# A change to a kernel

A Trainium2 kernel in raw Bass. Each change is traced through the code before it is run; then its result is given, and at the end why.

## The inputs

From the reference program:

~~~python
D_MODEL = 1024
BATCH = 1
SEQ = 256
DEPTH = 1
N_HEADS = 8
HEAD_DIM = 64
ATTN_WIDTH = N_HEADS * HEAD_DIM
MOBA_BLOCK = 256
MOBA_TOPK = 3
MOBA_Q_CHUNK = 64
POOL_WINDOWS = (2, 4, 8, 16)
POOL_GROUPS = len(POOL_WINDOWS)
POOL_WIDTH = D_MODEL // 2
POOL_GROUP_WIDTH = POOL_WIDTH // POOL_GROUPS
N_BRANCHES = 2
IN_WIDTH = 3 * ATTN_WIDTH + POOL_WIDTH + N_BRANCHES * D_MODEL
REL_BUCKETS = 32
REL_MAX_DIST = 128
N_EXPERT_GROUPS = 4
EXPERTS_PER_GROUP = 8
N_EXPERTS = N_EXPERT_GROUPS * EXPERTS_PER_GROUP
EXPERT_TOPK = 2
D_EXPERT = D_MODEL // 2
N_MOD = 6
EPS = 1e-6
NEG_INF = -1e30
DEPTH_2 = 2
HGRN_WIDTH = D_MODEL // 4
HGRN_HEADS = HGRN_WIDTH // HEAD_DIM
HGRN_CHUNK = 64
FOURIER_WIDTH = D_MODEL // 4
FOURIER_GROUPS = FOURIER_WIDTH // HEAD_DIM
ATTN_WIDTH_2 = D_MODEL // 2
ATTN_HEADS = ATTN_WIDTH_2 // HEAD_DIM
MIX_WIDTH = HGRN_WIDTH + FOURIER_WIDTH + ATTN_WIDTH_2
DILATED_PATTERNS = ((128, 1), (512, 4), (2048, 16))
ROPE_THETA = 10000.0
D_FF = 4 * D_MODEL
def setup_inputs(seed=0):
    out = dict(first_inputs(seed))
    for name, value in second_inputs(seed + 1).items():
        if name != "x":
            out[name + "_2"] = value
    return out
def setup_inputs(seed=0):
    import zlib
    import numpy as np
    out = dict(_drawn_inputs(seed))
    spreads = {}
    factors = {'norm1_g': 3.507,
     'b_gate': 8.0,
     'rel_bias': 2.692,
     'b_router_group': 8.0,
     'b_router_expert': 6.841,
     'attn_norm_w_2': 3.903,
     'hgrn_lower_bounds_2': 4.699,
     'final_norm_w_2': 2.698}
    for name, (base, spread) in spreads.items():
        noise = np.random.default_rng([zlib.crc32(name.encode()), seed]).standard_normal(out[name].shape)
        drawn = base * np.exp(spread * noise) if base else spread * noise
        out[name] = jnp.asarray(drawn.astype(out[name].dtype))
    for name, factor in factors.items():
        out[name] = (out[name] * factor).astype(out[name].dtype)
    return out
~~~

## The kernel

This version passes the check below. Parts that the changes do not touch are left out, as marked.

~~~python
import concourse.bass as bass
import concourse.mybir as mybir
import numpy as np
from concourse.alu_op_type import AluOpType as ALU
F32 = mybir.dt.float32
I32 = mybir.dt.int32
ACT = mybir.ActivationFunctionType
AX = mybir.AxisListType
P = 128
D = 1024
S = 256
KC = D // P
ST = S // P
HEADS, DH = 8, 64
# ... lines 15 to 19 left out
NE = GROUPS * PER_GROUP
SLOTS = 64
# ... lines 22 to 25 left out
DEPTH2 = 2
# ... lines 27 to 33 left out
TILE = 2048
R = 12
T_ADA, T_IN, T_BRANCH, T_OUT = 24, 16, 4, 4
T_EXPERT = 6
T_LAYER = 12 + 4 + 16 + 16
N_TILES = T_ADA + T_IN + T_BRANCH + T_OUT + NE * T_EXPERT + DEPTH2 * T_LAYER
PRM = {}
# ... lines 41 to 55 left out
NB_ROW = 3 * P
def constants():
    c = np.zeros((P, N_CST), np.float32)
    pos, row = np.arange(S), np.arange(P)
# ... lines 60 to 92 left out
    for g, w in enumerate(WINDOWS):
        for t in pos:
# ... lines 95 to 97 left out
    put("pool_a", a.reshape(4, ST, P, S).transpose(2, 0, 1, 3))
    return c
def slot_constants():
# ... lines 101 to 104 left out
    return np.concatenate([tri, np.broadcast_to(places, (P, P)), np.broadcast_to(ready.astype(np.float32), (P, NE))], 1)
# ... lines 106 to 116 left out
    t[BUCKETS, ~past] = NEG
    return t
T_EXP = T_ADA + T_IN + T_BRANCH + T_OUT
# ... lines 120 to 126 stand in the diff
FIRST_SLOTS = (R + 5, R + 3, R + 2, 0, 1, 2, 3, 4, 5, AHEAD, R, R + 1, 6, 7, 8, 9, 10, R + 4, 11, KEPT)
ONCE = {19: AHEAD}
EARLY = len(FIRST_SLOTS)
LAST_HALVES = {PAIRS * 12 - 6: "last_up", PAIRS * 12 - 2: "last_down"}
def first_slots():
    rest = [n for n in range(EARLY) if n not in ONCE]
# ... lines 133 to 135 left out
    tile_of.update(zip(again, rest))
# ... lines 137 to 142 left out
def slots():
    slot, use, before, last, uses = [], [], [], {}, {}
    for t in range(N_TILES):
        n = t % R if t < T_EXP else expert_slot(t - T_EXP) if t < T_LAYERS else (t - T_LAYERS) % RL
        slot.append(n)
        use.append(uses.get(n, 0))
        before.append(last.get(n, -1))
# ... lines 150 to 156 stand in the diff
        "mix_half o_half col_a col_b x_kept last_up last_down pick_ready pickw_ready gathered x_dve gy_act gy_dve "
        "silu_done act_ready act_turned a_copied put_turned put_ready last_scattered "
        "over_ready over_filled over_diag over_cb over_cbs over_gate over_up over_silu over_mul over_a over_done over_h "
        "sig_ready forget log_in log_f keys cum_ready "
        "ex_in ex_out decay pair_half_0 pair_half_1 far_out at_ready at_sum placed o_square o_scaled hg_ready q_turned k_turned rot_b rot_a rot_ready folded "
        "last_recip last_root h_last score_max score_exp prob_ready hid_ready relu_done first_product sum_ready sum_used diff_ready x_down two_added").split()
class Count:
    def __init__(self, sem):
        self.sem, self.n = sem, 0
    def up(self, ins):
        ins.then_inc(self.sem, 1)
        self.n += 1
        return ins
class Use:
    def __init__(self, n, use, ap):
        self.n, self.use, self.ap = n, use, ap
class G:
    def __init__(self, nc, ctx, dram, out):
        self.nc, self.dram, self.out = nc, dram, out
        sem = lambda n: ctx.enter_context(nc.semaphore(n))
        self.s = {n: sem(n) for n in SEMS}
        self.slot_filled = [sem(f"slot_filled_{i}") for i in range(R + RX + 2)]
        self.bank_full = [sem(f"bank_full_{i}") for i in range(8)]
        self.bank_free = [sem(f"bank_free_{i}") for i in range(8)]
        self.step = Count(self.s["dve_step"])
# ... lines 182 to 187 left out
        self.ring = [fix(f"ring{i}", TILE) for i in range(R)]
# ... lines 189 to 197 left out
        self.posi = fix("posi", S, I32)
# ... lines 199 to 202 left out
    def area(self, name, cols, dt=F32):
# ... lines 204 to 213 left out
    def c(self, name, a=0, n=None):
        lo, hi = CST[name]
        if name == "hmask":
            return self.pool_a[:, a:a + n]
        return self.cst[:, lo + a:(lo + a + n) if n is not None else hi]
# ... lines 219 to 229 left out
    def full(self, e, *key):
        u = self.at[key]
        e.wait_ge(self.bank_full[u.n], u.use + 1)
# ... lines 233 to 235 left out
    def evac(self, e, *key):
        u = self.at[key]
        e.wait_ge(self.bank_free[u.n], u.use + 1)
    def last(self, u, ins):
        return ins.then_inc(self.bank_full[u.n], 1)
    def filled(self, e, t):
        e.wait_ge(self.slot_filled[SLOT[t]], 16 * (USE[t] + 1))
        return self.ring[SLOT[t]]
    def hand_back(self, ins):
        if self.owed:
            ins.then_inc(self.s["slots_freed"], 1)
            self.owed -= 1
        return ins
    def after(self, e):
        if self.step.n:
            e.wait_ge(self.step.sem, self.step.n)
# ... lines 252 to 254 left out
        self.add, self.causal, self.out, self.pbuf, self.ptbuf = add, causal, out, pbuf, ptbuf
# ... lines 256 to 260 left out
def memory(g):
# ... lines 262 to 305 left out
    g.none = running[:, 0:1]
# ... lines 307 to 346 left out
    g.m_all = g.area("hm", NL * 2 * S)
    g.m = [g.m_all[:, n * 2 * S:(n + 1) * 2 * S].rearrange("p (c t) -> p c t", c=2) for n in range(NL)]
    g.xw = g.m_all[:, 0:KC * S].rearrange("p (k t) -> p k t", k=KC)
    g.sq3 = g.m_all[:, KC * S:2 * KC * S].rearrange("p (k t) -> p k t", k=KC)
    g.prob = [g.m_all[:, h * 2 * S:(h + 1) * 2 * S] for h in range(4)]
    g.prob_t = [g.m_all[:, (4 + h) * 2 * S:(5 + h) * 2 * S] for h in range(4)]
# ... lines 353 to 357 left out
    g.tmp4 = g.mix[:, 4:8, :]
    g.inv1, g.inv12, g.r1 = g.cum[:, 0, :], g.cum[:, 1, :], g.uT[:, 0, :]
    g.V = g.cum[:, 0:2, :]
# ... lines 361 to 372 stand in the diff
    g.one_a = g.AL[:, 768:768 + P]
def first_attention(g):
    def add(hd, qt):
# ... lines 376 to 382 left out
    def first_score(e):
        e.wait_ge(g.s["bias_in"], 32)
# ... lines 385 to 395 left out
def layer_tile(l, j):
    return T_LAYERS + l * T_LAYER + j
ADA_TILES = [ada_tile(n) for n in FRONT] + [ada_tile(n) for n in range(8, T_ADA)]
OTHER_TILES = [t for t in range(T_EXP) if t not in ADA_TILES]
def slot_free(sp, g, t):
    old = BEFORE[t]
    if old < 0:
# ... lines 403 to 410 left out
        elif SLOT[t] == R + 4:
            sp.wait_ge(g.s["ada_placed"], 12)
        elif SLOT[t] == KEPT:
            sp.wait_ge(g.s["x_kept"], 16)
            sp.wait_ge(g.s["squares"], SQUARES[1] + KC)
        else:
            sp.wait_ge(g.s["mixed1"], KC)
        return
    if old in ADA_TILES:
        sp.wait_ge(g.s["ada_freed"], ADA_TILES.index(old) + 1)
    elif old < T_EXP:
        sp.wait_ge(g.s["slots_freed"], OTHER_TILES.index(old) + 1)
    elif T_EXP <= old < T_LAYERS:
        n = old - T_EXP
        sp.wait_ge(g.s["col_b" if n % 2 else "col_a"], n // 2 + 1)
    else:
        sp.wait_ge(g.s["slots_freed"], len(OTHER_TILES) + old - T_LAYERS + 1)
def sp_program(sp, g):
    w = g.dram["weights"]
    sp.dma_start(g.x_t[:, :], g.dram["x"]).then_inc(g.s["x_in"], 16)
    for t in [*range(T_EXP), *(T_EXP + n for n in FIRST_TILES)]:
        if SLOT[t] == KEPT:
            sp.wait_ge(g.s["h_scaled"], 2 * KC)
            sp.dma_start(g.dram["x_kept"], g.x_t[:, :]).then_inc(g.s["x_kept"], 16)
        slot_free(sp, g, t)
        sp.dma_start(g.ring[SLOT[t]][:, :], w[t]).then_inc(g.slot_filled[SLOT[t]], 16)
    for n in range(EARLY, PAIRS * 12, 2):
        halved = LAST_HALVES.get(n)
        first = slice(0, D if halved else TILE)
        for t in (T_EXP + n, T_EXP + n + 1):
            slot_free(sp, g, t)
            sp.dma_start(g.ring[SLOT[t]][:, first], w[t][:, first]).then_inc(g.slot_filled[SLOT[t]], 16)
        if halved:
            for t in (T_EXP + n, T_EXP + n + 1):
                sp.dma_start(g.ring[SLOT[t]][:, D:], w[t][:, D:]).then_inc(g.s[halved], 16)
    n = max(t for t in range(T_EXP, T_LAYERS) if SLOT[t] == KEPT) - T_EXP
    sp.wait_ge(g.s["col_b" if n % 2 else "col_a"], n // 2 + 1)
    sp.dma_start(g.x_t[:, :], g.dram["x_kept"]).then_inc(g.s["x_kept"], 16)
    sp.wait_ge(g.s["most_known"], 1)
    most = sp.value_load(g.most[0:1, 0:1])
    with sp.If(most > CAP):
        with sp.Fori(0, PAIRS) as i:
            for ex in range(2):
                sp.wait_ge(g.s["over_done"], i * 2 + (ex + 1))
                for n in range(T_EXPERT):
                    t = T_EXP + 4 * (n // 2) + 2 * (n % 2) + ex
                    sp.dma_start(g.ring[n][:, :], w[bass.ds(i * 12 + t, 1)].rearrange("a p f -> (a p) f")).then_inc(g.s["over_filled"], 16)
# ... lines 458 to 464 stand in the diff
ADDED = {0: 1, 1: 2, 3: 3, 4: 4, 5: 5, 6: 6}
def pe_norm_added(e, g, n):
    sq = g.sq2 if n else g.sq
# ... lines 468 to 470 left out
    for k in range(last + 1):
        ins = e.matmul(u.ap[:, 0:S], g.c("ones"), sq[:, k, :], start=k == 0, stop=k == last)
    g.last(u, ins)
def pe_norm_last(e, g):
    u = g.take(e, ("ss", 6))
    for k in (0, KC - 2, KC - 1):
# ... lines 477 to 480 left out
        ins = e.matmul(u.ap[:, 0:S], g.c("ones"), g.sq2[:, k, :], start=k == 0, stop=k == KC - 1)
    g.last(u, ins)
def pe_norm_two(e, g):
    u = g.take(e, ("ss", 2))
    for n, sq in enumerate((g.sq2, g.sq3)):
        e.wait_ge(g.s["two_added"], n + 1)
        ins = e.matmul(u.ap[:, n * S:(n + 1) * S], g.c("ones"), sq[:, 0, :], start=True, stop=True)
# ... lines 488 to 494 left out
        ins = e.matmul(u.ap[:, 0:S], w[:, k * width + j * P:k * width + (j + 1) * P], acts[:, k, :], start=k == 0, stop=k == kc - 1)
# ... lines 496 to 554 left out
def pe_ada_pair(e, g, m, bank=None):
# ... lines 556 to 560 left out
    else:
        e.wait_ge(g.s["ada_freed"], 2 * m + 2)
    stat, acc = (g.select, g.acc_pair[0]) if m < 4 else (g.c("ones", 0, 32), g.acc_pair[m % 2])
    for q in range(4):
        ins = e.matmul(u.ap[32 * q:32 * q + 32, 0:P].rearrange("p (n t i) -> p n t i", n=2, t=2), stat, acc[:, :, :, q, :], start=True, stop=True)
        if q == 0 and m < 4:
            ins.then_inc(g.s["ada_freed"], 2)
# ... lines 568 to 570 left out
def ada_turned(e, g, m):
    g.full(e, "ada", m)
    if m < 4:
        e.wait_ge(g.s["ada_freed"], 2 * m + 2)
# ... lines 575 to 581 stand in the diff
def pe_first(e, g, A):
    pe_unread(e, g, 10)
    g.cycle, g.turn = range(6), 0
# ... lines 585 to 602 left out
    def sums(m):
# ... lines 604 to 608 left out
    sums(0)
# ... lines 610 to 613 left out
    sums(1)
# ... lines 615 to 619 left out
    sums(2)
# ... lines 621 to 625 left out
    sums(3)
# ... lines 627 to 634 left out
    e.wait_ge(g.s["tab_in"], 48)
    g.last(u, e.matmul(u.ap[0:HEADS, 0:NB_ROW], g.rb[0:BUCKETS, 0:HEADS], g.tab[0:BUCKETS, :], start=True, stop=True))
    for j in range(4):
        w = g.filled(e, in_tile(4 + j))
        pe_tokens(e, g, ("vu", j), w, g.h, ready)
# ... lines 640 to 646 stand in the diff
        w = g.filled(e, in_tile(8 + j))
        for jj in range(2):
            pe_chunk(e, g, ("gate", 2 * j + jj), w, jj, 256, KC, g.h, ready)
# ... lines 650 to 653 left out
    for gr in range(4):
        u = g.take(e, ("dif", gr))
        g.evac(e, "vu", 3, 1)
        e.wait_ge(g.s["pool_in"], 16)
# ... lines 658 to 664 left out
    g.last(u, e.matmul(u.ap[:, 0:36], g.c("ones"), g.shift_sum, start=True, stop=True))
# ... lines 666 to 694 left out
        ins = e.matmul(u.ap[:, 0:36], g.xs[:, k, tt * P:(tt + 1) * P], g.p("w_router", k * 36, 36), start=k == 0, stop=k == KC - 1)
# ... lines 696 to 704 left out
        ins = e.transpose(u.ap[:, j * P:(j + 1) * P], g.xs[:, k, tt * P:(tt + 1) * P], g.c("ident"))
    g.last(u, ins)
def pe_keep_busy(e, g, n):
    u = g.take(e, ("unread",), 6)
    e.wait_ge(g.s["h_scaled"], 2 * KC)
    four = g.c("ones").unsqueeze(1).to_broadcast([P, 4, P])
    for i in range(n):
        ins = e.matmul(u.ap[:, 0:512].rearrange("p (n t) -> p n t", n=4), g.c("ones"), four, start=True, stop=True)
    g.last(u, ins)
def pe_route(e, g):
# ... lines 715 to 720 left out
    for tt in range(ST):
        ins = e.matmul(u.ap[:, tt:tt + 1], g.sq[:, 0, tt * P:(tt + 1) * P], g.c("ones", 0, 1), start=tt == 0, stop=True, skip_group_check=True)
# ... lines 723 to 727 left out
    tri, ones = g.slot_cst[:, 0:P], g.c("ones")
    u = g.take(e, ("rank",), 2)
    e.wait_ge(g.s["slots_in"], 16)
# ... lines 731 to 737 stand in the diff
    u = g.take(e, ("count",), 3)
    for n, (a, b) in enumerate(((g.before_0, g.before_1), (g.through_0, g.through_1))):
        e.matmul(u.ap[:, n * NE:(n + 1) * NE], ones, a, start=True, stop=False)
        ins = e.matmul(u.ap[:, n * NE:(n + 1) * NE], ones, b, start=False, stop=True)
# ... lines 742 to 749 left out
def pe_columns(e, g, tile, bank, blocks, stat, first, last, at=None):
    halved = LAST_HALVES.get(tile - T_EXP)
    pair = [g.filled(e, tile + ex) for ex in range(2)]
    for m in at or range(blocks):
        if halved and m == 2:
            e.wait_ge(g.s[halved], 32)
        for ex in range(2):
            ins = e.matmul(g.bank[bank][ex * SLOTS:(ex + 1) * SLOTS, :], stat(m, ex),
                           pair[ex][:, m * 512:(m + 1) * 512], start=first and m == 0, stop=last and m == blocks - 1)
            if m == blocks - 1:
                ins.then_inc(g.s["col_b" if ex else "col_a"], 1)
def pe_scatter(e, g, p, half, at=range(4)):
    gy, put = g.gy, g.put
    e.wait_ge(g.s["gy_dve" if half else "gy_act"], p + 1)
    for oc in range(4 * half + at[0], 4 * half + at[-1] + 1):
        ins = e.matmul(g.bank[4 + oc // 2][:, (oc % 2) * S:(oc % 2 + 1) * S], gy[:, oc * P:(oc + 1) * P], put[:, :],
                       start=p == oc % 2 == 0, stop=False, skip_group_check=True)
        if p == PAIRS - 1 and oc % 2 == 1:
            ins.then_inc(g.s["last_scattered"], 1)
def pe_experts(e, g):
# ... lines 770 to 814 left out
    for half in range(2):
        e.wait_ge(s["act_ready"], PAIRS + half)
# ... lines 817 to 821 left out
    e.wait_ge(s["pickw_ready"], PAIRS)
    for tt in range(ST):
        ins = e.transpose(g.bank[3 - b][:, tt * P:(tt + 1) * P], g.pickw[:, tt * P:(tt + 1) * P], g.c("ident"))
    ins.then_inc(s["put_turned"], 1)
    for half in range(2):
        e.wait_ge(s["a_copied"], PAIRS + half)
        pe_columns(e, g, tile + 8, b, EC, a, True, True, (2 * half, 2 * half + 1))
    pe_columns(e, g, tile + 10, b + 1, EC, a, True, True, (0, 1))
    e.wait_ge(s["put_ready"], PAIRS)
# ... lines 831 to 874 left out
def pe_layer(e, g, l):
# ... lines 876 to 919 left out
        ins = e.matmul(u.ap[:, c * S:(c + 1) * S], g.c("headones"), g.tmp4[:, c, :], start=True, stop=True)
# ... lines 921 to 923 left out
    for c in range(2):
        u = g.take(e, ("four", l, c))
        e.wait_ge(s["late_in"], 16)
# ... lines 927 to 948 left out
    for j in range(4):
        w = g.filled(e, layer_tile(l, 12 + j))
# ... lines 951 to 959 left out
    for j in range(2):
        w = g.filled(e, layer_tile(l, 16 + j))
        for jj in range(2):
            oc = 2 * j + jj
            pe_chunk(e, g, ("up", l, oc), w, jj, 256, KC, g.xw, raw(1))
# ... lines 965 to 967 left out
    for i in range(SEVENS):
        pe_seven(e, g, l, i)
    w = g.filled(e, layer_tile(l, 18 + SEVENS))
    e.wait_ge(s["hid_ready"], UPS * (l + 1))
    for jj in range(2):
# ... lines 973 to 980 stand in the diff
    if i < UPS:
        return ("up7", l, i), 0, 1
    mp = (i - UPS) // 4
    return ("down7", l, mp), (i - UPS) % 4, 4 if mp < 3 else 3
# ... lines 985 to 992 stand in the diff
        t1 = g.t1_last
    if b == 0:
# ... lines 995 to 997 left out
    e.wait_ge(g.s["diff_ready"], 5 * l + (1 if i < UPS else b + 2))
    def product(u, at, a, act, first):
        for k in range(4):
            ins = e.matmul(u.ap[:, at * P:(at + 1) * P], a[:, k, :], act[:, k, :], start=k == 0 and (of == 1 or (b == 0 and first)),
# ... lines 1002 to 1005 left out
    product(x, 0, a11, b11, True)
    e.wait_ge(g.s["sum_ready"], SEVENS * l + i + 1)
    product(x, 2, s2, t2, False)
    product(y, 0, s1, t1, True)
    product(y, 1, s3, t3, False)
    product(y, 2, s4, b22, False).then_inc(g.s["sum_used"], 1)
    ins = product(x, 1, a12, b21, False)
    if b == of - 1:
        g.last(x, ins)
    ins = product(y, 3, a22, t4, False)
# ... lines 1016 to 1073 left out
def pe_channels(e, g, l, c):
    u = g.take(e, ("V", l, c))
    e.wait_ge(g.s["late_in"], 16)
# ... lines 1077 to 1172 left out
def act_first(e, g, A):
# ... lines 1174 to 1176 left out
    first = PRM["b_gate"][0]
    e.dma_start(g.prm[:, 0:first], g.dram["prm"][:, 0:first]).then_inc(s["prm_in"], 16)
    e.wait_ge(s["prm_in"], 16)
    e.activation(g.cact[:, :], g.p("c"), ACT.Silu).then_inc(s["cact_ready"], 1)
    e.wait_ge(s["x_in"], 16)
# ... lines 1182 to 1186 left out
    for m in range(4):
        if m:
            act_ada_rows(e, g, 2 * m)
            act_ada_rows(e, g, 2 * m + 1)
        for k in (2 * m, 2 * m + 1):
# ... lines 1192 to 1198 stand in the diff
    e.dma_start(g.prm[:, first:], g.dram["prm"][:, first:]).then_inc(s["prm_late"], 16)
    e.dma_start(g.pool_a[:, :], g.dram["cst"][:, a0:a1]).then_inc(s["pool_in"], 16)
    for oc in range(8):
# ... lines 1202 to 1206 left out
    e.activation(g.rope[:, S:2 * S], r, ACT.Sin, scale=g.c("sign")).then_inc(s["rope_ready"], 1)
# ... lines 1208 to 1211 left out
    e.wait_ge(s["row_out"], 16)
    e.wait_ge(s["prm_late"], 16)
# ... lines 1214 to 1224 left out
    e.activation(g.small[:, 44:45], g.c("ones", 0, 1), ACT.Sqrt)
# ... lines 1226 to 1230 left out
def act_place(e, g, p):
    s = g.s
    to = {ex: g.x_s[:, :, ex * SLOTS:(ex + 1) * SLOTS] for ex in range(2)}
    if p == 0:
        e.wait_ge(s["starts_ready"], 1)
        first = e.value_load(g.start_i[0:1, 1:2], min_val=0, max_val=P * gathered_by(0) - SLOTS)
        for h in range(2):
            four = slice(4 * h, 4 * h + 4)
            e.wait_ge(s["x_dve"], h + 1)
            e.copy(to[1][:, four, :], g.x_all[:, four, bass.ds(first, SLOTS)]).then_inc(s["x_placed"], 1)
            e.copy(to[0][:, four, :], g.x_all[:, four, 0:SLOTS]).then_inc(s["x_placed"], 1)
        return
    for ex in range(2):
        first = e.value_load(g.start_i[0:1, 2 * p + ex:2 * p + ex + 1], min_val=0, max_val=P * gathered_by(p) - SLOTS)
# ... lines 1245 to 1248 left out
        e.copy(to[ex], g.x_all[:, :, bass.ds(first, SLOTS)]).then_inc(s["x_placed"], 1)
def act_experts(e, g):
    s = g.s
    act_place(e, g, 0)
    for p in range(PAIRS):
# ... lines 1254 to 1265 left out
        else:
            for half in range(2):
                two = slice(half * 256, half * 256 + 256)
                e.wait_ge(s["act_turned"], p + half + 1)
                e.copy(g.a_s[:, two], g.bank[b + 1 if half else 2 - b][:, two]).then_inc(s["a_copied"], 1)
# ... lines 1271 to 1290 left out
def act_layer(e, g, l):
    s = g.s
    if l == 0:
        for k in range(KC):
            e.wait_ge(s["x_moe"], k + 1)
            e.activation(g.sq2[:, k, :], g.x[:, k, :], ACT.Square).then_inc(s["squares"], 1)
            e.activation(g.sq3[:, k, :], g.x[:, k, :], ACT.Square, scale=g.p("gf", k, 1)).then_inc(s["squares"], 1)
# ... lines 1298 to 1346 left out
    D = g.D[1].rearrange("p (h s x) -> p h s x", h=4, s=ST)
# ... lines 1348 to 1381 left out
    for j in range(4):
        g.evac(e, "lout", l, j)
        e.activation(g.sq2[:, 2 * j:2 * j + 2, :], g.x[:, 2 * j:2 * j + 2, :], ACT.Square).then_inc(s["squares"], 1)
# ... lines 1385 to 1393 stand in the diff
    x = g.full(e, *key, 0)
    e.copy(g.one_a, x[:, 0:P]).then_inc(g.s["first_product"], 1)
def act_down(e, g, l, k):
# ... lines 1397 to 1402 left out
def act_turn_halves(e, g, l, which):
    src, dst = ((g.cq, g.cq_turned), (g.ck, g.ck_turned))[which]
    for c in range(4):
        g.evac(e, "in", l, 10 + 4 * which + c)
    if l:
        e.wait_ge(g.s["sum_used"], SEVENS * l)
# ... lines 1409 to 1441 left out
def act_program(e, g):
# ... lines 1443 to 1465 left out
    for tt in range(ST):
        e.wait_ge(g.s["h_last"], tt + 1)
        e.dma_start(g.out[:, tt * KC * P:(tt + 1) * KC * P], g.h_t[:, tt * KC * P:(tt + 1) * KC * P]).then_inc(g.s["result_out"], 16)
    e.wait_ge(g.s["result_out"], 32)
def dve_inv(e, g, key, ps, scr, n, scaled, done):
    ins = e.tensor_scalar(scr, ps, 1.0 / n, EPS, ALU.mult, ALU.add)
# ... lines 1472 to 1507 left out
def dve_ada(e, g, n):
# ... lines 1509 to 1517 left out
        ins = e.scalar_tensor_tensor(out=o, in0=w[:, k * 256:(k + 1) * 256], scalar=g.cact[:, k:k + 1], in1=o, op0=ALU.mult, op1=ALU.add)
        if k < KC - 1:
            g.step.up(ins)
    ins.then_inc(g.s["ada_freed"], 1)
def dve_ada_bias(e, g, m):
# ... lines 1523 to 1525 left out
    lo, apart = (2 * m, 8) if m < 4 else (4 * m, 2)
    four = lambda a: a[:, lo:lo + 2 * apart].rearrange("p (n t) -> p n t", n=2)[:, :, 0:2]
    first = g.column.rearrange("p (n t i) -> p n t i", n=2, t=2)[:, :, :, 0]
    e.tensor_tensor(four(g.mod), first, four(g.p("b_ada")), ALU.add).then_inc(g.s["ada_placed"], 1)
def dve_first(e, g, A):
    s, step = g.s, g.step
    e.wait_ge(s["cact_ready"], 1)
    e.tensor_copy(g.spread, g.cact[:, :].unsqueeze(2).to_broadcast([P, KC, 32])).then_inc(s["cact_spread"], 1)
    e.wait_ge(s["prm_in"], 16)
    e.tensor_copy(g.select, g.p("every32").to_broadcast([P, 32])).then_inc(s["select_ready"], 1)
# ... lines 1536 to 1539 left out
    for m in range(4):
        dve_ada_bias(e, g, m)
        e.wait_ge(s["ada_placed"], m + 1)
        two = slice(2 * m, 2 * m + 2)
        step.up(e.scalar_tensor_tensor(out=g.sc1[:, two], in0=g.mod[:, 8 + 2 * m:10 + 2 * m], scalar=1.0, in1=g.p("g1", 2 * m, 2),
                                       op0=ALU.add, op1=ALU.mult))
# ... lines 1546 to 1552 left out
    e.wait_ge(s["tab_in"], 48)
    e.wait_ge(s["prm_late"], 16)
# ... lines 1555 to 1574 left out
    e.tensor_tensor(g.shift_parts.rearrange("p (k r) -> p k r", k=KC), g.p("w_router").rearrange("p (k r) -> p k r", k=KC),
                    g.mod[:, 24:32].unsqueeze(2).to_broadcast([P, KC, 36]), ALU.mult).then_inc(s["shift_routed"], 1)
# ... lines 1577 to 1598 left out
    step.up(e.scalar_tensor_tensor(out=g.sc2[:, :], in0=g.mod[:, 32:40], scalar=1.0, in1=g.p("g2"), op0=ALU.add, op1=ALU.mult))
    sc2_done = step.n
    for oc in range(KC):
# ... lines 1602 to 1608 left out
        if oc == 0:
            e.wait_ge(step.sem, sc2_done)
# ... lines 1611 to 1620 left out
def dve_angles(e, g):
    s, step = g.s, g.step
    ang, kf, r, r2 = g.pbuf[0:4]
    ki = g.posi[:, :]
    two_pi = 2 * np.pi
    c1 = 6.28125
    c2 = 0.0019350051879882812
    c3 = two_pi - c1 - c2
    pi = float(np.nextafter(np.float32(np.pi), np.float32(0)))
# ... lines 1630 to 1637 stand in the diff
    d(e.tensor_copy(ki, kf))
    d(e.tensor_copy(kf, ki))
    d(e.scalar_tensor_tensor(out=r, in0=kf, scalar=-c1, in1=ang, op0=ALU.mult, op1=ALU.add))
# ... lines 1641 to 1647 left out
def dve_bounds_first(e, g):
    s, step = g.s, g.step
    raw, m, e0 = g.p("lb_raw"), g.small[:, 48:52], g.small[:, 52:60]
    def d(ins):
        step.up(ins)
        g.after(e)
    d(e.tensor_tensor(m, raw[:, 0:4], raw[:, 4:8], ALU.max))
    d(e.tensor_tensor(e0[:, 0:4], raw[:, 0:4], m, ALU.subtract))
    e.tensor_tensor(e0[:, 4:8], raw[:, 4:8], m, ALU.subtract).then_inc(s["lb_diff"], 1)
def dve_bounds(e, g):
    s, step = g.s, g.step
    lb, m, e0, total = g.lb, g.small[:, 48:52], g.small[:, 52:60], g.small[:, 60:64]
    def d(ins):
        step.up(ins)
        g.after(e)
    step.up(e.tensor_tensor(g.gfw[:, :], g.p("gf"), g.p("layer", 0, KC), ALU.mult))
# ... lines 1664 to 1673 left out
def dve_route(e, g):
    s, step, rt = g.s, g.step, g.rt
# ... lines 1676 to 1698 left out
    e.tensor_tensor(g3, zg, bc(m, GROUPS), ALU.subtract).then_inc(s["route_exp_in"], 1)
# ... lines 1700 to 1716 left out
    e.tensor_tensor_scan(out=g.running_all, data0=g.c("ones", 0, 1).to_broadcast([P, ST * NE]), data1=rt["picked"][:, :], initial=0.0, op0=ALU.mult,
                         op1=ALU.add).then_inc(s["summed"], 1)
    e.tensor_tensor(df, tops[1], tops[0], ALU.subtract).then_inc(s["route_exp_in"], 1)
# ... lines 1720 to 1726 left out
    ins = e.scalar_tensor_tensor(out=g.place, in0=ps[:, 0:2 * NE].rearrange("p (s e) -> p s e", s=ST), scalar=1.0 - 2 * P,
                                 in1=v3(rt["picked"]), op0=ALU.add, op1=ALU.mult)
# ... lines 1729 to 1768 left out
        ins = e.scalar_tensor_tensor(out=o, in0=g.iota, scalar=at[:, ST + tt:ST + tt + 1], in1=o, op0=ALU.is_equal, op1=ALU.add)
# ... lines 1770 to 1776 left out
def dve_chunk_in(e, g, c, bank):
    for half in range(2):
        e.wait_ge(g.s["gathered"], 2 * c + half + 1)
        e.tensor_tensor(g.x_all[:, 4 * half:4 * half + 4, c * P:(c + 1) * P],
                        g.bank[bank + half][:, :].rearrange("p (k t) -> p k t", k=4),
                        g.mod[:, 24 + 4 * half:28 + 4 * half].unsqueeze(2).to_broadcast([P, 4, P]), ALU.add).then_inc(g.s["x_dve"], 1)
def dve_experts(e, g):
# ... lines 1784 to 1786 left out
    for p in range(PAIRS):
# ... lines 1788 to 1794 left out
        for two in (slice(0, 512),) if p < PAIRS - 1 else (slice(0, 256), slice(256, 512)):
            e.tensor_tensor(g.act[:, two], g.act[:, two], g.bank[b + 1][:, two], ALU.mult).then_inc(s["act_ready"], 1)
# ... lines 1797 to 1827 left out
def dve_add_two(e, g):
    added = [0, 0]
    for j in range(1, 4):
        for n, sq in enumerate((g.sq2, g.sq3)):
            e.wait_ge(g.s["squares"], SQUARES[2] + 4 * j + 3 + n)
            if j > 1:
                e.wait_ge(g.step.sem, added[n])
            g.step.up(e.tensor_tensor(sq[:, 0:2, :], sq[:, 0:2, :], sq[:, 2 * j:2 * j + 2, :], ALU.add))
            added[n] = g.step.n
    for n, sq in enumerate((g.sq2, g.sq3)):
        e.wait_ge(g.step.sem, added[n])
# ... lines 1839 to 1845 left out
    ins = e.scalar_tensor_tensor(out=g.inv12, in0=ps[:, S:2 * S], scalar=1.0 / D, in1=g.inv1, op0=ALU.mult, op1=ALU.mult)
# ... lines 1847 to 1859 left out
    ins = e.tensor_tensor(to, to, sq[:, j * per:(j + 1) * per, :], ALU.add)
# ... lines 1861 to 1864 left out
def dve_layer(e, g, l):
    s, step = g.s, g.step
    l0 = PRM["layer"][0] + 16 * l
    scale2 = g.prm[:, l0 + 8:l0 + 16]
    low, rest = g.lb[:, 8 * l:8 * l + 4], g.lb[:, 8 * l + 4:8 * l + 8]
# ... lines 1870 to 1881 left out
    for c in range(4):
        e.wait_ge(s["sig_ready"], 4 * l + c + 1)
        e.tensor_scalar(g.sg[:, c, :], g.sg[:, c, :], rest[:, c:c + 1], low[:, c:c + 1], ALU.mult, ALU.add).then_inc(s["forget"], 1)
# ... lines 1885 to 1907 left out
    for i in range(4):
        c = 2 * (i % 2)
        s2, r2 = (g.cq if i < 2 else g.ck)[:, c:c + 2, :], (g.cq_turned if i < 2 else g.ck_turned)[:, c:c + 2, :]
        e.wait_ge(s["q_turned" if i < 2 else "k_turned"], 64 * (l + 1))
        e.tensor_tensor(r2, r2, sin, ALU.mult).then_inc(s["rot_b"], 1)
        e.tensor_tensor(s2, s2, cos, ALU.mult).then_inc(s["rot_a"], 1)
        e.wait_ge(s["rot_b"], 4 * l + i + 1)
        e.wait_ge(s["rot_a"], 4 * l + i + 1)
        e.tensor_tensor(s2, s2, r2, ALU.add).then_inc(s["rot_ready"], 1)
# ... lines 1917 to 1950 left out
    for oc in range(4):
        ps = g.full(e, "up", l, oc)
        g.read(("up", l, oc), e.tensor_tensor(g.hid[:, oc, :], ps[:, 0:S], g.rs2, ALU.mult))
    for oc in range(4):
        g.evac(e, "up", l, oc)
        ins = e.scalar_tensor_tensor(out=g.hid[:, oc, :], in0=g.hid[:, oc, :], scalar=0.0, in1=g.hid[:, oc, :], op0=ALU.max,
                               op1=ALU.mult)
    step.up(ins)
# ... lines 1959 to 1961 left out
    for i in range(SEVENS):
        key, b, of = seven_block(l, i)
        if i < UPS:
            dve_seven(e, g, key, (UPS + 4) * l + i + 1, g.hid[:, 4 + 2 * i:6 + 2 * i, :].rearrange("p c t -> p (c t)"))
        elif b == of - 1:
# ... lines 1967 to 1974 stand in the diff
                dve_add_squares(e, g, 4 + 2 * l, 5, 1)
                continue
            ins.then_inc(s["x_down"], 1)
            e.wait_ge(s["x_down"], 3 * l + mp + 1)
            for oc in (2 * mp, 2 * mp + 1):
                e.tensor_scalar(g.xw[:, oc, :], g.x[:, oc, :], last[:, w1 + oc:w1 + oc + 1], None, ALU.mult).then_inc(s["xw"], 1)
            for oc in (2 * mp - 2, 2 * mp - 1):
                if oc > 0:
                    dve_add_squares(e, g, 4 + 2 * l, oc, 1)
        if i + 2 < SEVENS:
            dve_weight_sums(e, g, l, i + 2)
        if i in (2, 6, 10, 13):
            done = i // 4
            if done == 0:
                e.wait_ge(step.sem, chunks_done)
            e.wait_ge(s["hid_ready"], UPS * l + 4 * done + 2)
            dve_differences(e, g, g.hid[:, 8 * done:8 * done + 8, :], g.hid_diff[done], g.t1_last if done == 3 else None)
# ... lines 1992 to 1997 left out
        e.tensor_scalar(g.xw[:, k, :], g.x[:, k, :], last[:, w1 + k:w1 + k + 1], None, ALU.mult).then_inc(s["xw"], 1)
    for k in (KC - 2, KC - 1):
        if l == 0:
# ... lines 2001 to 2028 stand in the diff
    x = g.full(e, *key, 0)
    e.wait_ge(g.s["first_product"], n)
    g.read((*key, 0), e.tensor_tensor(two(out[:, 0:256]), twice(g.one_a), two(x[:, P:3 * P]), ALU.add))
    g.evac(e, *key, 0)
    y = g.full(e, *key, 1)
    g.step.up(e.tensor_tensor(two(g.pair_a), twice(out[:, P:2 * P]), two(y[:, 0:2 * P]), ALU.add))
    g.after(e)
    g.step.up(e.tensor_tensor(out[:, P:3 * P], g.pair_a, y[:, 2 * P:4 * P], ALU.add))
    g.read((*key, 1), e.tensor_tensor(out[:, 3 * P:4 * P], g.pair_a[:, P:2 * P], y[:, 0:P], ALU.add))
def dve_layer_score(e, g, l, h):
    pr, m = g.prob[h % 4], g.small[:, 4 * h:4 * h + 2]
    if h == 0:
        e.wait_ge(g.s["decay"], 32 * (l + 1))
        e.wait_ge(g.s["late_in"], 16)
# ... lines 2043 to 2048 left out
def dve_layer_prob(e, g, l, h):
    total = g.small[:, 4 * h + 2:4 * h + 4]
    e.wait_ge(g.s["score_exp"], 16 * l + 2 * h + 2)
    g.step.up(e.reciprocal(total, total))
# ... lines 2053 to 2055 left out
        ins = e.tensor_scalar(pr, pr, total[:, qt:qt + 1], None, ALU.mult)
# ... lines 2057 to 2065 left out
def dve_decay_gap(e, g, l, dr, lv):
# ... lines 2067 to 2069 left out
    if lv >= HALVED:
        e.wait_ge(s["decay"], 2 * u - 2)
        for c in range(2):
# ... lines 2073 to 2075 left out
            e.tensor_tensor(o, a0, a1, ALU.subtract).then_inc(s["ex_in"], 1)
# ... lines 2077 to 2084 left out
    for side in range(2):
# ... lines 2086 to 2088 left out
        e.tensor_tensor(o, a0, a1, ALU.subtract).then_inc(s["ex_in"], 1)
# ... lines 2090 to 2110 left out
def dve_pairs(e, g, l, dr):
    s = g.s
    mask = g.c("hmask", dr * NM * HB, NM * HB)
    e.wait_ge(s["mask_in"], 16)
# ... lines 2115 to 2127 left out
def dve_last(e, g):
    s = g.s
    ps = g.full(e, "ss", 6)
    for tt in range(ST):
        t = slice(tt * P, (tt + 1) * P)
        g.step.up(e.tensor_scalar(g.scr2[:, t], ps[:, t], 1.0 / D, EPS, ALU.mult, ALU.add))
    for tt in range(ST):
        t = slice(tt * P, (tt + 1) * P)
        g.after(e)
        e.reciprocal(g.scr2[:, t], g.scr2[:, t]).then_inc(s["last_recip"], 1)
    for tt in range(ST):
        t = slice(tt * P, (tt + 1) * P)
        e.wait_ge(s["last_root"], tt + 1)
        half = g.h_t[:, tt * KC * P:(tt + 1) * KC * P].rearrange("p (k t) -> p k t", k=KC)
        e.tensor_tensor(half, g.xw[:, :, t], g.rs2[:, t].unsqueeze(1).to_broadcast([P, KC, P]), ALU.mult).then_inc(s["h_last"], 1)
def dve_program(e, g):
# ... lines 2144 to 2157 left out
            e.tensor_scalar(g.xw[:, k - 1, :], g.x[:, k - 1, :], g.gfw[:, k - 1:k], None, ALU.mult).then_inc(g.s["xw"], 1)
    for l in range(DEPTH2):
        dve_layer(e, g, l)
# ... lines 2161 to 2167 stand in the diff
    for qt in range(ST):
        nk = (qt + 1) * P
        src = bass.AP(g.dram["row"].tensor, 0, [[1, P], [NB_ROW, HEADS], [1, nk]])
        o = 0 if qt == 0 else HEADS * P
        e.dma_start(g.bias[:, o:o + HEADS * nk].rearrange("p (h k) -> p h k", h=HEADS), src).then_inc(s["bias_in"], 16)
# ... lines 2173 to 2185 stand in the diff
    up, down = g.uT[:, :, 1:P], g.uT[:, :, S - 1:P:-1]
    e.tensor_copy(g.fold[:, :, :, 0], g.uT.rearrange("p c (n t) -> p c n t", n=2)[:, :, :, 0]).then_inc(g.s["folded"], 1)
    e.tensor_tensor(g.fold[:, :, 0, 1:P], up, down, ALU.add).then_inc(g.s["folded"], 1)
    e.tensor_tensor(g.fold[:, :, 1, 1:P], up, down, ALU.subtract).then_inc(g.s["folded"], 1)
def build(nc, ctx, dram, out):
    g = G(nc, ctx, dram, out)
# ... lines 2192 to 2208 left out
def kernel(**inputs):
# ... lines 2210 to 2213 left out
    vec = lambda v: v.reshape(-1, P).T
    def cols(w, width):
        k, n = w.shape
        return w.reshape(k // P, P, n // width, width).transpose(2, 1, 0, 3).reshape(-1, P, (k // P) * width)
    w_in = a["w_in"][0]
    branch = np.concatenate([cols(a["w_branch_attn"][0], 512), cols(a["w_branch_pool"][0], 512), cols(a["w_out"][0], 256)])
    first = np.empty((T_EXP, P, TILE), np.float32)
    for place, parts in ((ada_tile, cols(a["w_ada"][0], 256)), (in_tile, cols(w_in, 256)), (branch_tile, branch)):
        for n, part in enumerate(parts):
            first[place(n)] = part
    tiles = [first]
    wg, wu = (a[n][0].reshape(NE, 2, 4, P, DE).transpose(0, 1, 3, 2, 4).reshape(NE, 2, P, TILE)
              for n in ("w_expert_gate", "w_expert_up"))
    wd = a["w_expert_down"][0].reshape(NE, EC, P, 2, 512).transpose(0, 3, 2, 1, 4).reshape(NE, 2, P, TILE)
    ex = np.stack([wg, wu, wd], 1).reshape(NE // 2, 2, 3, 2, P, TILE).transpose(0, 2, 3, 1, 4, 5).reshape(-1, P, TILE)
    tiles.append(ex)
    for l in range(DEPTH2):
# ... lines 2231 to 2234 left out
                 part(6 * W + 1024, 512)]
        tiles += [cols(o, 256) for o in order]
        tiles += [cols(a["w_out_2"][l], 256), cols(a["w_up_2"][l], 256)]
# ... lines 2238 to 2243 stand in the diff
        prm[:, lo:hi] = v.reshape(P, hi - lo)
    put("b_ada", vec(a["b_ada"][0]))
    put("g1", vec(a["norm1_g"][0]))
# ... lines 2247 to 2253 left out
    put("layer", np.concatenate([v for l in range(DEPTH2) for v in (vec(a["attn_norm_w_2"][l]), vec(a["mlp_norm_w_2"][l]))], 1))
    put("lb_raw", vec(a["hgrn_lower_bounds_2"].reshape(-1)))
    put("b_router", np.broadcast_to(np.concatenate([a["b_router_group"][0], a["b_router_expert"][0]]), (P, 36)))
    wr = np.concatenate([a["w_router_group"][0], a["w_router_expert"][0]], 1)
    put("w_router", wr.reshape(KC, P, 36).transpose(1, 0, 2))
    put("pool_w", a["pool_w"][0].transpose(1, 0, 2))
    x = np.ascontiguousarray(a["x"][0].T.reshape(KC, P, S).transpose(1, 0, 2)).reshape(P, KC * S)
    arrays = {"weights": weights, "prm": prm, "x": x, "cst": constants(), "tab": bias_table(), "slots": slot_constants(),
              "rel": np.ascontiguousarray(a["rel_bias"]), "pos": np.ascontiguousarray(a["positions_2"]).astype(np.int32).reshape(1, S)}
    nc = bacc.Bacc("TRN2", target_bir_lowering=False, num_devices=1)
    dram = {k: nc.dram_tensor("in_" + k, v.shape, mybir.dt.from_np(v.dtype), kind="ExternalInput").ap() for k, v in arrays.items()}
    dram["row"] = nc.dram_tensor("bias_rows", (HEADS, NB_ROW), F32, kind="Internal").ap()
    dram["x_kept"] = nc.dram_tensor("x_kept", (P, KC * S), F32, kind="Internal").ap()
    out = nc.dram_tensor("out", (P, KC * S), F32, kind="ExternalOutput").ap()
    with ExitStack() as ctx:
        build(nc, ctx, dram, out)
    r = run_bass_kernel_spmd(nc, [{"in_" + k: v for k, v in arrays.items()}], core_ids=[0])
    y = r.results[0]["out"].reshape(P, ST, KC, P)
    return y.transpose(1, 3, 2, 0).reshape(1, S, D)
~~~

## The check

Each version is built for the chip and then run in the instruction-level simulator with its race detector on. The run must end, and the outputs must be finite and agree with the reference within bounds. A version can fail by a data race, a semaphore race, a deadlock, NaN or inf, wrong values, a read of memory that it has not written, or a refusal by the build. The simulator fills memory that was never written with NaN and refuses most reads of bytes that still belong to an earlier tile. The race detector takes semaphore waits and drains, with what follows from them, as order. Queue order serves between TensorE's matmuls and transposes, except in the row-tile case below; on another engine it does not order a compute instruction's write after an earlier compute instruction's read, whatever the distance. It also counts as data races, when nothing orders them, two engines on one PSUM bank and 32-partition quadrant, reads included; two matmuls from different row tiles of one tiling mode into one bank and quadrant; and two Pool instructions in which different Q7 cores both read or both write the same 16 partitions, the cores being counted from each operand's start partition. A wait on an engine's compute instruction covers its earlier compute instructions. Most reads of SBUF or PSUM bytes last written under another tensor's name are refused, padding included.

## Change 1, to the kernel above

~~~diff
--- before.py
+++ after.py
@@ -120,7 +120,8 @@
 T_LAYERS = T_EXP + NE * T_EXPERT
 PAIRS = NE // 2
 RX = 6
-RL = 8
+RL = 7
+ADDED_AHEAD = 4
 UPS = 14
 SEVENS = UPS + 15
 AHEAD, KEPT = R + RX, R + RX + 1
@@ -150,7 +151,8 @@
         uses[n], last[n] = use[-1] + 1, t
     return slot, use, before
 SLOT, USE, BEFORE = slots()
-SEMS = ("x_in prm_in prm_late ones_set none_set cst_in late_in tab_in pos_in pool_in row_out bias_in mask_in slots_in result_out slots_freed ada_freed "
+PAIR_USES = [sum(SLOT[t] == RL + b for t in range(T_LAYERS)) for b in range(ADDED_AHEAD)]
+SEMS = ("x_in prm_in prm_late memory_set pair_added_0 pair_added_1 cst_in late_in tab_in pool_in row_out bias_in mask_in slots_in result_out slots_freed ada_freed "
         "cact_ready cact_spread ada_rows ada_turned ada_placed select_ready squares sq_added recip root h_scaled h_shifted trig_ready rope_ready lb_diff lb_exp "
         "dve_step shift_routed rms_ready route_exp_in route_exp_out picked summed x_placed starts_ready most_known x_moe xw x_out "
         "row_max row_exp prob mixed1 "
@@ -361,12 +363,13 @@
     g.fold = g.pool_a[:, 4 * NM * HB:4 * NM * HB + 2 * S].rearrange("p (c n t) -> p c n t", c=2, n=2)
     g.top = hid_off
     g.hid = g.chunks("hid", 32)
-    g.sums = [g.ring[RL + n] for n in range(2)]
-    g.cq_turned, g.ck_turned = (g.ring[RL][:, n * 4 * S:(n + 1) * 4 * S].rearrange("p (c t) -> p c t", c=4) for n in range(2))
+    g.added = [g.ring[RL + n // 2][:, (n % 2) * 1024:(n % 2 + 1) * 1024] for n in range(ADDED_AHEAD)]
+    g.sums = [g.ring[RL + 2][:, n * 1024:(n + 1) * 1024] for n in range(2)]
+    g.cq_turned, g.ck_turned = (g.ring[RL + 2][:, n * 4 * S:(n + 1) * 4 * S].rearrange("p (c t) -> p c t", c=4) for n in range(2))
     near_cols = g.sq2.rearrange("p h t -> p (h t)")
     apart = lambda a, n: a[:, n * 512:(n + 1) * 512].rearrange("p (k t) -> p k t", k=4)
     g.h_diff = [apart(near_cols, n) for n in range(3)]
-    rest = [apart(a, n) for a in (g.ring[RL + 2], g.ring[RL + 3], g.m_all[:, KC * S:2 * KC * S]) for n in range(4)]
+    rest = [apart(a, n) for a in (g.ring[RL + 3], g.ring[RL + 4], g.m_all[:, KC * S:2 * KC * S]) for n in range(4)]
     g.hid_diff = [rest[3 * b:3 * b + 3] for b in range(4)]
     g.pair_a, g.pair_c = g.AL[:, 0:256], g.AL[:, 256:768]
     g.t1_last = apart(near_cols, 3)
@@ -458,7 +461,26 @@
         sp.wait_ge(g.s["over_done"], NE + 1)
     for t in range(T_LAYERS, N_TILES):
         slot_free(sp, g, t)
-        sp.dma_start(g.ring[SLOT[t]][:, :], w[t]).then_inc(g.slot_filled[SLOT[t]], 16)
+        cols = slice(0, 1536 if seven_number(t) is not None else TILE)
+        sp.dma_start(g.ring[SLOT[t]][:, cols], w[t][:, cols]).then_inc(g.slot_filled[SLOT[t]], 16)
+        m = seven_number(t - ADDED_AHEAD + 1)
+        if m is not None:
+            sp_pair(sp, g, w[t - ADDED_AHEAD + 1], m)
+    for t in range(N_TILES - ADDED_AHEAD + 1, N_TILES):
+        if seven_number(t) is not None:
+            sp_pair(sp, g, w[t], seven_number(t))
+def seven_number(t):
+    l, j = divmod(t - T_LAYERS, T_LAYER)
+    return SEVENS * l + j - 18 if t >= T_LAYERS and 18 <= j < 18 + SEVENS else None
+def sp_pair(sp, g, tile, m):
+    if m >= ADDED_AHEAD:
+        sp.wait_ge(g.s["sum_used"], m - ADDED_AHEAD + 1)
+    else:
+        sp.wait_ge(g.s["col_a"], 6 * PAIRS)
+        sp.wait_ge(g.s["col_b"], 6 * PAIRS)
+    b = m % ADDED_AHEAD
+    twice = tile[:, 1536:2048].unsqueeze(1).to_broadcast([P, 2, 512])
+    sp.dma_start(g.added[b].rearrange("p (n c) -> p n c", n=2), twice).then_inc(g.slot_filled[RL + b], 16)
 SQUARES = {0: 0, 1: 4, 2: 12, 3: 28, 4: 32, 5: 40, 6: 44}
 RECIPS = {0: 1, 1: 2, 2: 4, 3: 5, 4: 6, 5: 7, 6: 8}
 ROOTS = {0: 1, 1: 2, 2: 4, 3: 6, 4: 7, 5: 9, 6: 10}
@@ -575,7 +597,7 @@
     e.wait_ge(g.s["ada_turned"], 2 * (m + 1) if m < 4 else 8 + 3 * (m - 3))
     return g.at["ada", m].ap
 def pe_unread(e, g, n):
-    e.wait_ge(g.s["ones_set"], 1)
+    e.wait_ge(g.s["memory_set"], 1)
     twice = g.c("ones").unsqueeze(1).to_broadcast([P, 2, P])
     for i in range(n):
         e.matmul(g.bank[5][:, 0:S].rearrange("p (n t) -> p n t", n=2), g.c("ones"), twice, start=True, stop=True)
@@ -640,7 +662,7 @@
         g.owed += 1
         if j == 2:
             pe_ada_pair(e, g, 4)
-    e.wait_ge(g.s["cst_in"], 16)
+    e.wait_ge(g.s["cst_in"], 32)
     e.wait_ge(g.s["prm_late"], 16)
     pe_attention_step(e, g, A, 0)
     for j in range(8):
@@ -731,7 +753,7 @@
     e.wait_ge(g.s["picked"], 1)
     e.matmul(u.ap[:, 0:2 * NE], tri, g.rt["picked"][:, :], start=True, stop=False)
     e.wait_ge(g.s["summed"], 1)
-    e.wait_ge(g.s["none_set"], 1)
+    e.wait_ge(g.s["memory_set"], 2)
     e.matmul(u.ap[:, 0:NE], ones, g.before_0, start=False, stop=False)
     e.matmul(u.ap[:, NE:2 * NE], ones, g.through_0, start=False, stop=False)
     g.last(u, e.matmul(u.ap[:, 0:2 * NE], ones, g.before_1.unsqueeze(1).to_broadcast([P, ST, NE]), start=False, stop=True))
@@ -973,8 +995,15 @@
         pe_chunk(e, g, ("down", l, jj), w, jj, 256, KC, g.hid[:, 24:32, :], lambda k: None)
     g.owed += 1
 def quarters(w):
-    v = w[:, :].rearrange("p (j k i c) -> p j k i c", j=2, k=4, i=2)
-    return [[v[:, j, :, i, :] for j in range(2)] for i in range(2)]
+    return [w[:, n * 512:(n + 1) * 512].rearrange("p (k c) -> p k c", k=4) for n in range(3)]
+def sums_of(g, m):
+    a, b = g.added[m % ADDED_AHEAD], g.sums[m % 2]
+    return [s[:, n * 512:(n + 1) * 512].rearrange("p (k c) -> p k c", k=4) for n in range(2) for s in (a, b)]
+def pair_copied(e, g, m):
+    b, use = m % ADDED_AHEAD, m // ADDED_AHEAD
+    e.wait_ge(g.slot_filled[RL + b], 16 * (PAIR_USES[b] + use + 1))
+def pair_added(e, g, m):
+    e.wait_ge(g.s["pair_added_%d" % (m % 2)], 16 * (m // 2 + 1))
 def token_quarters(a):
     return [[a[:, 4 * j:4 * j + 4, t * P:(t + 1) * P] for t in range(2)] for j in range(2)]
 def seven_block(l, i):
@@ -985,8 +1014,8 @@
 def pe_seven(e, g, l, i):
     key, b, of = seven_block(l, i)
     w = g.filled(e, layer_tile(l, 18 + i))
-    (a11, a12), (a21, a22) = quarters(w)
-    s1, s2, s3, s4 = (g.sums[i % 2][:, n * 512:(n + 1) * 512].rearrange("p (k c) -> p k c", k=4) for n in range(4))
+    a22, a11, a12 = quarters(w)
+    s1, s2, s3, s4 = sums_of(g, SEVENS * l + i)
     (b11, t1), (b21, b22) = token_quarters(g.h if i < UPS else g.hid[:, 8 * b:8 * b + 8, :])
     t2, t3, t4 = g.h_diff if i < UPS else g.hid_diff[b]
     if i >= UPS and b == 3:
@@ -1192,7 +1221,7 @@
             e.wait_ge(s["h_scaled"], k + 1)
             e.activation(g.h[:, k, :], g.h[:, k, :], ACT.Identity, bias=g.mod[:, k:k + 1]).then_inc(s["h_shifted"], 1)
     e.dma_start(g.cst[:, P:early], g.dram["cst"][:, P:early]).then_inc(s["cst_in"], 16)
-    e.dma_start(g.posi[:, :], g.dram["pos"].to_broadcast([P, S])).then_inc(s["pos_in"], 16)
+    e.dma_start(g.posi[:, :], g.dram["pos"].to_broadcast([P, S])).then_inc(s["cst_in"], 16)
     e.dma_start(g.tab[0:BUCKETS, :], g.dram["tab"][0:BUCKETS, :]).then_inc(s["tab_in"], 16)
     e.dma_start(g.tab_neg[0:HEADS, :], g.dram["tab"][BUCKETS:BUCKETS + 1, :].to_broadcast([HEADS, NB_ROW])).then_inc(s["tab_in"], 16)
     e.dma_start(g.rb[0:BUCKETS, :], g.dram["rel"]).then_inc(s["tab_in"], 16)
@@ -1385,9 +1414,11 @@
     act_root(e, g, 3 + 2 * l, g.rs2, g.scr2)
     for i in range(UPS):
         two = g.hid[:, 4 + 2 * i:6 + 2 * i, :]
+        plus, minus = g.hid[:, 4 + 2 * i, :], g.hid[:, 5 + 2 * i, :]
         act_first_product(e, g, ("up7", l, i))
         g.evac(e, "up7", l, i, 1)
-        e.activation(two, two, ACT.Relu).then_inc(s["relu_done"], 1)
+        e.activation(plus, plus, ACT.Relu)
+        e.activation(minus, minus, ACT.Relu, scale=-1.0).then_inc(s["relu_done"], 1)
         e.wait_ge(s["relu_done"], UPS * l + i + 1)
         e.activation(two, two, ACT.Square).then_inc(s["hid_ready"], 1)
 def act_first_product(e, g, key):
@@ -1630,8 +1661,7 @@
     def d(ins):
         step.up(ins)
         g.after(e)
-    e.wait_ge(s["pos_in"], 16)
-    e.wait_ge(s["cst_in"], 16)
+    e.wait_ge(s["cst_in"], 32)
     d(e.tensor_copy(ang, ki))
     d(e.tensor_scalar(ang, ang, g.c("invf"), None, ALU.mult))
     d(e.tensor_scalar(kf, ang, 1.0 / two_pi, None, ALU.mult))
@@ -1967,8 +1997,9 @@
             mp = (i - UPS) // 4
             dve_seven(e, g, key, (UPS + 4) * l + UPS + mp + 1, g.pair_c)
             g.evac(e, *key, 1)
-            two = g.x[:, 2 * mp:2 * mp + 2, :].rearrange("p c t -> p (c t)")
-            ins = e.tensor_tensor(two, two, g.pair_c, ALU.add)
+            plus, minus = g.x[:, 2 * mp, :], g.x[:, 2 * mp + 1, :]
+            step.up(e.tensor_tensor(plus, plus, g.pair_c[:, 0:S], ALU.add))
+            ins = e.tensor_tensor(minus, minus, g.pair_c[:, S:2 * S], ALU.subtract)
             if mp == 3:
                 step.up(ins)
                 dve_add_squares(e, g, 4 + 2 * l, 4, 1)
@@ -2001,28 +2032,26 @@
             dve_add_squares(e, g, 4, k, 1)
 def dve_weight_sums(e, g, l, i):
     w = g.filled(e, layer_tile(l, 18 + i))
-    (a11, a12), (a21, a22) = quarters(w)
-    s1, s2, s3, s4 = (g.sums[i % 2][:, n * 512:(n + 1) * 512].rearrange("p (k c) -> p k c", k=4) for n in range(4))
-    if i >= 2 or l:
-        e.wait_ge(g.s["sum_used"], SEVENS * l + i - 1)
-    g.step.up(e.tensor_tensor(s1, a21, a22, ALU.add))
-    first = g.step.n
-    g.step.up(e.tensor_tensor(s3, a11, a21, ALU.subtract))
-    e.wait_ge(g.step.sem, first)
-    g.step.up(e.tensor_tensor(s2, s1, a11, ALU.subtract))
+    a22, a11, a12 = quarters(w)
+    m = SEVENS * l + i
+    s1, s2, s3, s4 = sums_of(g, m)
+    if m >= 2:
+        e.wait_ge(g.s["sum_used"], m - 1)
+    pair_added(e, g, m)
+    g.step.up(e.tensor_tensor(s2, s1, a11, ALU.add))
     g.after(e)
-    e.tensor_tensor(s4, a12, s2, ALU.subtract).then_inc(g.s["sum_ready"], 1)
+    e.tensor_tensor(s4, a12, s2, ALU.add).then_inc(g.s["sum_ready"], 1)
 def dve_differences(e, g, a, diff, t1=None):
     (b11, b12), (b21, b22) = token_quarters(a)
     t2, t3, t4 = diff
     g.step.up(e.tensor_tensor(t3, b22, b12, ALU.subtract))
     g.after(e)
     t1 = b12 if t1 is None else t1
-    g.step.up(e.tensor_tensor(t1, b12, b11, ALU.subtract))
+    g.step.up(e.tensor_tensor(t1, b11, b12, ALU.subtract))
     g.after(e)
-    g.step.up(e.tensor_tensor(t2, b22, t1, ALU.subtract))
+    g.step.up(e.scalar_tensor_tensor(out=t2, in0=t1, scalar=-1.0, in1=b22, op0=ALU.mult, op1=ALU.subtract))
     g.after(e)
-    e.tensor_tensor(t4, b21, t2, ALU.subtract).then_inc(g.s["diff_ready"], 1)
+    e.scalar_tensor_tensor(out=t4, in0=t2, scalar=-1.0, in1=b21, op0=ALU.mult, op1=ALU.subtract).then_inc(g.s["diff_ready"], 1)
 def dve_seven(e, g, key, n, out):
     two = lambda a: a.rearrange("p (n t) -> p n t", n=2)
     twice = lambda a: a.unsqueeze(1).to_broadcast([P, 2, P])
@@ -2161,7 +2190,7 @@
     dve_last(e, g)
 def pool_program(e, g):
     s = g.s
-    e.memset(g.c("ones"), 1.0).then_inc(s["ones_set"], 1)
+    e.memset(g.c("ones"), 1.0).then_inc(s["memory_set"], 1)
     g.evac(e, "row")
     e.dma_start(g.dram["row"], g.row[0:HEADS, :]).then_inc(s["row_out"], 16)
     e.wait_ge(s["row_out"], 16)
@@ -2173,13 +2202,22 @@
     e.wait_ge(s["bias_in"], 32)
     g.full(e, "pol", 3)
     e.dma_start(g.slot_cst[:, :], g.dram["slots"]).then_inc(s["slots_in"], 16)
-    e.memset(g.none, 0.0).then_inc(s["none_set"], 1)
+    e.memset(g.none, 0.0).then_inc(s["memory_set"], 1)
     e.wait_ge(s["last_scattered"], 4)
     e.dma_start(g.pool_a[:, 0:2 * NM * HB], g.dram["cst"][:, CST["pool_a"][1]:]).then_inc(s["mask_in"], 16)
     early, late = CST["lnmask"][0], CST["pool_a"][0]
     e.dma_start(g.cst[:, early:late], g.dram["cst"][:, early:late]).then_inc(s["late_in"], 16)
     for l in range(DEPTH2):
         pool_fold(e, g, l)
+        for i in range(SEVENS):
+            pool_add(e, g, l, i)
+def pool_add(e, g, l, i):
+    m = SEVENS * l + i
+    if m >= 2:
+        pair_added(e, g, m - 2)
+    pair_copied(e, g, m)
+    tile = g.dram["weights"][layer_tile(l, 18 + i)]
+    e.dma_start(g.added[m % ADDED_AHEAD], tile[:, 0:1024], accum_op=ALU.add).then_inc(g.s["pair_added_%d" % (m % 2)], 16)
 def pool_fold(e, g, l):
     for c in range(2):
         g.evac(e, "in", l, 8 + c)
@@ -2238,6 +2276,10 @@
         tiles.append(np.stack([cols(part, 256) for part in np.split(a["w_down_2"][l], 4)], 1))
     weights = np.concatenate([t.reshape(-1, P, TILE) for t in tiles])
     assert weights.shape[0] == N_TILES, weights.shape
+    for l in range(DEPTH2):
+        sevens = weights[layer_tile(l, 18):layer_tile(l, 18 + SEVENS)]
+        v = sevens.reshape(SEVENS, P, 2, 4, 2, 128)
+        sevens[:] = np.concatenate([v[:, :, j, :, i].reshape(SEVENS, P, 512) for i, j in ((1, 1), (0, 0), (0, 1), (1, 0))], 2)
     prm = np.zeros((P, N_PRM), np.float32)
     def put(name, v):
         lo, hi = PRM[name]
~~~

### Trace

**Step 1. The hunks.**
1. `RL = 7`, `ADDED_AHEAD = 4`: layer tiles cycle over ring slots 0 to 6.
2. `PAIR_USES`; SEMS loses `ones_set`, `none_set` and `pos_in`, and gains `memory_set`, `pair_added_0` and `pair_added_1`.
3. `memory`: `added` in rings 7 and 8, `sums` and `cq_turned`/`ck_turned` in ring 9, differences in rings 10 and 11.
4. SP: seven-tiles load 1536 columns; `sp_pair` copies the last 512 twice.
5. `memory_set` waits of 1 and 2; `cst_in` rises to 32.
6. `quarters`, `sums_of`, `pair_copied`, `pair_added`, `pe_seven`.
7. ACT: two Relu, one with scale -1.
8. DVE: x updated as plus and minus; weight sums and differences with new signs.
9. Pool: `pool_add` with an accumulating DMA.
10. Host: the quarters are reordered.

**Step 2. Host layout.** A tile is [P, 8, 256], so `v` has axes (j, k, i, 128). The old names were a(i,j) = `v[:, j, :, i, :]`. The new order (i,j) = (1,1),(0,0),(0,1),(1,0) gives columns 0:512 a22, 512:1024 a11, 1024:1536 a12, 1536:2048 a21. `a22, a11, a12 = quarters(w)` agrees, and the load `slice(0, 1536 ...)` covers all three. The slice from `layer_tile(l, 18)` holds 29 tiles, so the final down tile at j = 47 keeps its layout and loads all 2048 columns.

**Step 3. Do the signs work out?** The copy gives added = [a21, a21], and the accumulation adds [a22, a11]. `sums_of` yields a0, b0, a1, b1: s1 = a21+a22, s2 in sums, s3 = a21+a11, s4 in sums. Then s2 = s1+a11 and s4 = a12+s2.

Take the old scheme with the second output row negated (a21 and a22 become their negatives). Its s1 is -(a21+a22), s2 is -(a21+a22+a11), s3 is a11+a21, and s4 is a12+(a21+a22+a11). The new s1, s2 and a22 are therefore negatives of those factors, while s3 and s4 equal theirs. The partners t1, t2 and t4 must flip. New t1 = b11-b12 is flipped. t2 = -t1-b22 is old t1-b22, flipped. t4 = -t2-b21 is old t2-b21, flipped. t3 is unchanged, as it should be. Row one comes out plain and row two negated.

The Relu on `minus` uses `scale=-1.0`, and the down step subtracts the second half. Both restore the sign.

**Step 4. ACT and DVE neighbours.** The first Relu carries no increment, but the wait on `relu_done` follows the second, and a wait on a compute instruction covers earlier compute ones of its engine. Square therefore sees both chunks. For x, `plus` precedes `minus`, which carries `x_down`; the same rule covers it. `pair_c` is read after `g.evac(e, *key, 1)`, whose increment is on the last write of `dve_seven`. For mp = 3 both take step counts. The scalar_tensor_tensor operands are SBUF with an immediate, which is legal.

**Step 5. Is `added` ordered?** The chain for buffer m%4 is SP copy, `slot_filled[RL + b]`, Pool accumulation, `pair_added`, DVE, `sum_ready`, PE, `sum_used`, then the next copy.

For m = 4, SP waits for `sum_used` 1, so seven 0 is done. For m = 30 it waits for 27, so seven 26 is done. The last, m = 57, waits for 54. The `sum_used` increment sits on the s4 product, after the s1, s2 and s3 products. PE reads s1 and s3 only after `sum_ready`, and DVE raises that after `pair_added(e, g, m)`. So the PE needs no wait of its own.

The DMA page of the Trainium skill warns that an accumulate reads its destination and writes it later with nothing holding the bytes. Here Pool waits for the full copy count first, and the next copy is far behind, so no other write falls between. That page also puts accumulation on the GpSimd queue only, which is where it is issued; fp32 on both sides means no cast. The broadcast is on the source, which may repeat.

**Step 6. Semaphore counts.** `slot_filled[7..10]` also counted ordinary tiles, hence `PAIR_USES[b]`. For m below 4, SP first waits for `col_a` and `col_b` of 96. Each pair makes six `pe_columns` calls that reach the last block, split calls included, and 16 pairs give 96. PE had waited for each earlier fill, so no old increment is outstanding. Layer tiles now use slots 0 to 6, so none follows on 7 to 10.

`pair_added_0` for m = 0, 2, 4 needs 16, 32, 48, and Pool waits for m-2 before issuing m. Two DMAs are never in flight on one of these semaphores. This is the hazard behind the skill's one-semaphore-per-slot advice, and the wait removes it.

**Step 7. Ring 9 shared by the turned halves and sums.** Before, the halves lay in `sums[0]`; now they cover both sums. For l = 1 `act_turn_halves` waits for `sum_used` of 29, all of layer 0. In the other direction, sums 0 and 1 are written after the rotations feed later PE work; the call sites are left out. The loop itself begins after `g.full(e, "up", l, oc)`. Both sides are views of one ring tensor, so no foreign name arises. Later writes wait for `sum_used` of m-1, freeing parity m%2; PE and DVE now both index by m.

**Step 8. Can SP block itself?** Tile m+3 is issued before pair m and reuses the slot of tile m-4. Seven m-4 needs pair m-4, issued long before. DVE at iteration i needs pair i+2, hence tile i+5 and release of tile i-2. PE may advance through seven i+1 with sums already made, so a release on the following seven suffices. For pairs 0 and 1 the tiles j = 21 and 22 need tiles 14 and 15 back, ahead of the up chunks. The exact hand-back lines in `pe_seven` are left out.

At the layer boundary, j = 47, then tiles 0 and 1 of layer 1, bring pairs 26, 27 and 28. The last loop brings j = 45 and 46. Every pair is issued once.

Pool finishes 29 adds before `pool_fold` of layer 1. Those adds depend only on layer 0, so no cycle forms.

**Step 9. Merged semaphores.** Both printed `cst_in` waits ask for 32, so either DMA order is safe. A wait of 16 elsewhere would be in lines left out. `memory_set` of 1 is met by the ones memset; the none memset follows Pool waits on `bias_in` and PE's "pol", which lie after `pe_unread`. Three names leave and three arrive, so the semaphore total is unchanged. No SBUF tensor is added.

**Step 10. Weighing.** No printed line yields a fault. The riskiest new access is the accumulation into `added`, closed by `pair_copied(e, g, m)` before it and `pair_added(e, g, m)` ahead of `sum_ready`. The remaining doubt is the smaller slot margin together with unseen hand-back lines, where a deadlock would be the form. The forecast is a pass.

Verdict before the run: it passes the check (chance of passing: 79 in 100).

### Result

The version passed the check. It also gave the right result on a Trainium2 chip.

## Why change 1 passed

A near version deadlocked:

~~~text
DeadlockException: Deadlock detected!
simulate(): machine quiescent with 47 timeline(s) still parked — deadlock:
  core 0 I-11607: parked on SemWait { wait: SyncWait { sync_type: semaphore, id: 247, ant_name: Some("bank_full_7"), wait_mode: sem_ge_imm, wait_value: Some(43), wait_reg: None }, receive_overhead_ns: 8 }
  core 0 I-11814: parked on SemWait { wait: SyncWait { sync_type: semaphore, id: 227, ant_name: Some("slot_filled_7"), wait_mode: sem_ge_imm, wait_value: Some(464), wait_reg: None }, receive_overhead_ns: 8 }
[cut]
~~~

From that version to this one:

~~~diff
--- before.py
+++ after.py
@@ -467,4 +467,7 @@
         if m is not None:
             sp_pair(sp, g, w[t - ADDED_AHEAD + 1], m)
+    for t in range(N_TILES - ADDED_AHEAD + 1, N_TILES):
+        if seven_number(t) is not None:
+            sp_pair(sp, g, w[t], seven_number(t))
 def seven_number(t):
     l, j = divmod(t - T_LAYERS, T_LAYER)
~~~

The easy place to break is the end of the SP tile loop. A pair is copied three tiles late, by `m = seven_number(t - ADDED_AHEAD + 1)`. The last tile is j = 47 of layer 1, so the loop ends with j = 44, which is m = 55. Pairs 56 and 57 (j = 45, 46) have no later tile to trigger them. `for t in range(N_TILES - ADDED_AHEAD + 1, N_TILES)` visits j = 45, 46, 47 and copies exactly those two.

The near version lacks that loop. Its message shows a wait of 464 on `slot_filled_7`. By `16 * (PAIR_USES[b] + use + 1)` that is 29 fills counted on that semaphore. `slot_filled_7` is buffer 0's semaphore, and m = 56 has use 14, so `PAIR_USES[0]` would be 14. The waiter is thus likely Pool's `pair_copied` for m = 56, for a copy never issued. The `bank_full_7` waiter is likely held behind products that need those sums; the message is cut and does not say.

The rule comes from the code: every count a wait asks for on a semaphore that DMAs raise, such as `slot_filled`, needs a DMA that is issued. At the layer boundary later tiles exist, so pairs 26 to 28 come with j = 47 and the next layer's tiles 0 and 1.

The trace in hindsight. The forecast was right. Step 8 decided it: "The last loop brings j = 45 and 46" names the loop whose absence deadlocked the near version, and the recount gives m = 56 and 57.

One statement there is too strong as worded: "Pool finishes 29 adds before `pool_fold` of layer 1". Pool issues 29, but at m = 28 it waits only for add 26, so adds 27 and 28 may still be in flight when Pool reaches the waits that open `pool_fold`. Nothing depends on the difference, since DVE waits for both. Step 5 is also too strong where it says "seven 0 is done" and "seven 26 is done": the products with a12 and a22 come after the `sum_used` increment. The products that read `added` and `sums` are over by then, which is all that the next copy needs.

Steps 6, 7 and 8 rested partly on left-out lines: the column calls, the rotation call sites and the hand-backs. The pass settles the open deadlock doubt over slots for this version.

To carry over. When copies in a loop are issued a fixed number of trips behind the loop index, list the items whose trigger lies past the last trip, and check that a tail loop issues each one that a later wait counts.
